# A change to a kernel

A Trainium2 kernel in Tile. Each change is traced through the code before it is run; then its result is given, and at the end why.

## The inputs

From the reference program:

~~~python
D_MODEL = 2048
BATCH = 1
SEQ = 256
DEPTH = 2
N_EVEN = (DEPTH + 1) // 2
N_ODD = DEPTH // 2
BRANCH = D_MODEL
MIX_WIDTH = 2 * BRANCH
A_HEAD_DIM = 128
A_HEADS = BRANCH // A_HEAD_DIM
A_CHUNK = 32
B_GROUPS = 8
B_GROUP_DIM = BRANCH // B_GROUPS
C_CONV = 3
D_HEAD_DIM = 64
D_HEADS = BRANCH // D_HEAD_DIM
D_GROUPS = 4
D_HPG = D_HEADS // D_GROUPS
D_STATE = 128
D_CONV = 3
D_CHUNK = 64
D_XBC = BRANCH + 2 * D_GROUPS * D_STATE
EPS = 1e-6
EV_SIZES = (BRANCH, BRANCH, BRANCH, BRANCH, BRANCH, BRANCH, BRANCH)
OD_SIZES = (BRANCH, BRANCH, BRANCH, BRANCH, BRANCH, D_XBC, 2 * D_HEADS)
EV_COLS = sum(EV_SIZES)
OD_COLS = sum(OD_SIZES)
kernel_name = "hybrid_hgrn2_fnet_shortconv_ssd_encoder"
_drawn_inputs = setup_inputs
def setup_inputs(seed: int = 0) -> dict:
    key = jax.random.key(seed)
    ks = jax.random.split(key, 18)
    f32 = jnp.float32
    nrm = lambda k, shape, s: jax.random.normal(k, shape, f32) * s
    dt_init = jnp.exp(jax.random.uniform(ks[14], (N_ODD, 2, D_HEADS), f32)
                      * (np.log(0.1) - np.log(0.001)) + np.log(0.001))
    return {
        "x": nrm(ks[0], (BATCH, SEQ, D_MODEL), 1.0),
        "norm_w": 1.0 + nrm(ks[1], (DEPTH, D_MODEL), 0.02),
        "final_norm_w": 1.0 + nrm(ks[2], (D_MODEL,), 0.02),
        "ev_w_in": nrm(ks[3], (N_EVEN, D_MODEL, EV_COLS), D_MODEL ** -0.5),
        "ev_w_out": nrm(ks[4], (N_EVEN, MIX_WIDTH, D_MODEL), MIX_WIDTH ** -0.5),
        "hgrn_lb_logits": nrm(ks[5], (DEPTH + 1, BRANCH), 0.1),
        "hgrn_norm_w": 1.0 + nrm(ks[6], (N_EVEN, BRANCH), 0.02),
        "fnet_w": nrm(ks[7], (N_EVEN, B_GROUPS, B_GROUP_DIM, B_GROUP_DIM), B_GROUP_DIM ** -0.5),
        "fnet_b": nrm(ks[8], (N_EVEN, BRANCH), 0.01),
        "od_w_in": nrm(ks[9], (N_ODD, D_MODEL, OD_COLS), D_MODEL ** -0.5),
        "od_w_out": nrm(ks[10], (N_ODD, MIX_WIDTH, D_MODEL), MIX_WIDTH ** -0.5),
        "sconv_w": nrm(ks[11], (N_ODD, C_CONV, BRANCH), C_CONV ** -0.5),
        "ssd_conv_w": nrm(ks[12], (N_ODD, D_CONV, D_XBC), D_CONV ** -0.5),
        "ssd_conv_b": nrm(ks[13], (N_ODD, D_XBC), 0.01),
        "ssd_dt_bias": dt_init + jnp.log(-jnp.expm1(-dt_init)),
        "ssd_a_log": jnp.log(jax.random.uniform(ks[15], (N_ODD, 2, D_HEADS), f32, 1.0, 16.0)),
        "ssd_d": 1.0 + nrm(ks[16], (N_ODD, D_HEADS), 0.1),
        "ssd_norm_w": 1.0 + nrm(ks[17], (N_ODD, BRANCH), 0.02),
    }
def setup_inputs(seed=0):
    import zlib
    import numpy as np
    out = dict(_drawn_inputs(seed))
    spreads = {}
    factors = {'final_norm_w': 7.647,
     'hgrn_norm_w': 5.823,
     'fnet_b': 25.534,
     'ssd_conv_b': 7.334,
     'ssd_norm_w': 19.548}
    for name, (base, spread) in spreads.items():
        noise = np.random.default_rng([zlib.crc32(name.encode()), seed]).standard_normal(out[name].shape)
        drawn = base * np.exp(spread * noise) if base else spread * noise
        out[name] = __import__('jax').numpy.asarray(drawn.astype(out[name].dtype))
    for name, factor in factors.items():
        out[name] = (out[name] * factor).astype(out[name].dtype)
    return out
~~~

## The kernel

This version passes the check below.

~~~python
from contextlib import ExitStack
import numpy as np
import concourse.bass as bass
from concourse import mybir
from concourse._compat import with_exitstack
F32 = mybir.dt.float32
F32R = mybir.dt.float32r
U32 = mybir.dt.uint32
AF = mybir.ActivationFunctionType
ALU = mybir.AluOpType
ADD, SUB, MUL, MIN, MAX = ALU.add, ALU.subtract, ALU.mult, ALU.min, ALU.max
P = 128
D = 2048
L = 256
KT = D // P
EPS = 1e-6
NC, NS = P + 1, P - 1
BIG = 2.0 ** 62
TINY = 2.0 ** -62
PCOL = {}
_n = 0
for _k, _w in (("nw0", 16), ("nw1", 16), ("fnw", 16), ("lb0", 16), ("lb1", 16), ("lb2", 16),
               ("hnw", 16), ("fb", 16), ("sc0", 16), ("sc1", 16), ("sc2", 16), ("cw0", 24),
               ("cw1", 24), ("cw2", 24), ("cb", 24), ("dsk", 16), ("snw", 16), ("f0", 16), ("f128", 16),
               ("dtb", 1), ("alog", 1)):
    PCOL[_k] = _n
    _n += _w
NPAR = -(-_n // 32) * 32
CCOL = {}
_n = 0
for _k, _w in (("ident", 128), ("o2048", 128)):
    CCOL[_k] = _n
    _n += _w
NCON = _n
ACOL = {}
_n = 0
for _k, _w in (("rf", 256), ("rb", 256), ("mf", 128), ("mb", 128), ("ml", 128),
               ("tc", 256), ("cl", 2 * NC), ("sl", 2 * NS)):
    ACOL[_k] = _n
    _n += _w
NACON = _n
def sub(t, off, dims):
    return bass.AP(t.tensor, t.offset + off, [t.ap[0]] + [tuple(d) for d in dims])
@with_exitstack
def encoder_kernel(ctx: ExitStack, tc, xT, xN, w_ev, w_evo, w_od, w_odo, fw, fnr, par, con, acon, tric, outN):
    nc = tc.nc
    V, S, PE = nc.vector, nc.scalar, nc.tensor
    cpool = ctx.enter_context(tc.tile_pool(name="cpool", bufs=1))
    wpool = ctx.enter_context(tc.tile_pool(name="wpool", bufs=1))
    tp = ctx.enter_context(tc.tile_pool(name="tp", bufs=1))
    sp = ctx.enter_context(tc.tile_pool(name="sp", bufs=1))
    ps = ctx.enter_context(tc.tile_pool(name="ps", bufs=1, space=bass.MemoryType.PSUM))
    dpool = ctx.enter_context(tc.tile_pool(name="dpool", bufs=1, space=bass.MemoryType.DRAM))
    S.preload_act_table_set("natural_log_exp_and_others")
    sp.tile([P, 56], F32, tag="fill", name="fill")
    parT = cpool.tile([P, NPAR], F32, tag="par", name="parT")
    conT = cpool.tile([P, NCON], F32, tag="con", name="conT")
    xx = cpool.tile([P, KT, 2, L], F32R, tag="xx", name="xx")
    mm = cpool.tile([P, 2 * KT, 2, L], F32R, tag="mm", name="mm")
    epsT = sp.tile([P, 1], F32, tag="eps", name="epsT")
    x1d = dpool.tile([2, P, D], F32, tag="x1d", name="x1d")
    rd = dpool.tile([64, L], F32, tag="rd", name="rd")
    def pcol(name, i):
        return parT[:, PCOL[name] + i:PCOL[name] + i + 1]
    def ccon(name):
        return conT[:, CCOL[name]:CCOL[name] + 128]
    lpool, N2, NPM = [], 8, 4
    def t1(name, n=L):
        return tp.tile([P, n], F32, tag="t1", name=name, bufs=18)
    def t2(name, shape=(2, L)):
        return lpool[0].tile([P, *shape], F32, tag="t2", name=name, bufs=N2)
    def psum(tag, name, bufs, shape=(512,)):
        return ps.tile([P, *shape], F32, tag=tag, name=name, bufs=bufs)
    def pmain(name):
        return psum("pm", name, NPM)
    def paux(name, shape=(512,)):
        return psum("px", name, 8 - NPM, shape)
    halves = [(src, i, h) for src, n in ((w_ev, 112), (w_evo, 32), (w_od, 105), (w_odo, 32))
              for i in range(n) for h in range(2)]
    n = 2 * (112 + 32)
    halves[n + 1], halves[n + 2] = halves[n + 2], halves[n + 1]
    loaded, ready, waiting = {}, {}, []
    state = {"load": 0, "next": 0, "use": 0}
    HK = KT // 2
    NRAW, NHL, AHEAD = 5, 3, 4
    endp = []
    def load():
        n = state["load"]
        state["load"] = n + 1
        src, i, h = halves[n]
        raw = wpool.tile([P, HK * P], F32, tag=f"raw{n % NRAW}", name=f"raw{n}")
        nc.sync.dma_start(out=raw, in_=src[i][:, h * HK * P:(h + 1) * HK * P])
        loaded[n] = raw
    def fetch():
        n = state["next"]
        state["next"] = n + 1
        if n >= state["load"]:
            load()
        raw = loaded.pop(n)
        kept = n - (len(halves) - 8)
        i = n % NHL if kept < 0 else kept % (2 * NHL)
        pool = wpool if i < NHL else endp[0]
        hi = pool.tile([P, HK * P], F32R, tag=f"hi{i}", name=f"hi{n}")
        lo = pool.tile([P, HK * P], F32R, tag=f"lo{i}", name=f"lo{n}")
        S.activation(hi, raw, AF.Copy)
        V.tensor_tensor(lo, raw, hi.bitcast(F32), SUB)
        ready[n] = (hi, lo)
    def later(n, fn):
        waiting.append((state["use"] + n, len(waiting), fn))
    def due(upto):
        while True:
            now = [w for w in waiting if w is not None and w[0] <= upto]
            if not now:
                return
            w = min(now)
            waiting[w[1]] = None
            w[2]()
    def flush():
        due(1 << 30)
    def half():
        n = state["use"]
        due(n)
        while state["next"] <= min(n + AHEAD, len(halves) - 1):
            fetch()
        state["use"] = n + 1
        return ready.pop(n)
    def gemm_half(out, a, k0, first, last):
        hi, lo = half()
        for k in range(HK):
            PE.matmul(out, lhsT=hi[:, k * P:(k + 1) * P], rhs=a[:, k0 + k].rearrange("p s n -> p (s n)"),
                      start=(first and k == 0), stop=False)
        for k in range(HK):
            PE.matmul(out[:, :L], lhsT=lo[:, k * P:(k + 1) * P], rhs=a[:, k0 + k, 0], start=False,
                      stop=(last and k == HK - 1))
    def gemm(out, a):
        for h in range(2):
            gemm_half(out, a, h * HK, h == 0, h == 1)
    def tproduct(outs, a, k0, n, lag=0):
        def one(b, u, w2, parts):
            for part in parts:
                for k in range(2):
                    for s_ in range(2 - part):
                        PE.matmul(outs[b], lhsT=a[:, k0 + 2 * u + k, s_, b * P:(b + 1) * P],
                                  rhs=w2[part][:, k * 4 * P:(k + 1) * 4 * P],
                                  start=(u == 0 and part == 0 and k == 0 and s_ == 0),
                                  stop=(u == n - 1 and part == 1 and k == 1))
        kept = []
        for u in range(n + lag):
            if u < n:
                kept.append(half())
            if lag:
                for b, v in ((0, u), (1, u - lag)):
                    if 0 <= v < n:
                        one(b, v, kept[v], (0, 1))
            else:
                for part in range(2):
                    for b in range(2):
                        one(b, u, kept[u], (part,))
    def proj(name):
        p = pmain(name)
        gemm(p, xx)
        return p
    def total(name, p):
        u = t1(f"{name}_u")
        S.activation(u, p[:, L:], AF.Copy)
        V.tensor_tensor(u, p[:, :L], u, ADD)
        return u
    def scaled(out, name, p, by):
        n = out.shape[0]
        V.tensor_tensor(out, total(name, p)[:n], by[:n], MUL)
    def split_by(dst, src, w=None):
        if w is None:
            S.activation(dst[:, 0], src, AF.Copy)
            V.tensor_tensor(dst[:, 1], src, dst[:, 0].bitcast(F32), SUB)
        else:
            S.activation(dst[:, 0], src, AF.Copy, scale=w)
            V.scalar_tensor_tensor(dst[:, 1], src, w, dst[:, 0].bitcast(F32), MUL, SUB)
    def rsqrt(name, ms, n):
        pool = tp if n > 8 else sp
        r = pool.tile([P, n], F32, tag=f"rs{n}", name=f"{name}_r", bufs=2)
        t = pool.tile([P, n], F32, tag=f"rs{n}", name=f"{name}_t", bufs=2)
        S.activation(t, ms, AF.Ln, bias=epsT)
        S.activation(r, t, AF.Exp, scale=-0.5)
        V.tensor_tensor(t, r, r, MUL)
        V.scalar_tensor_tensor(t, ms, EPS, t, ADD, MUL)
        V.tensor_scalar(t, t, -0.5, 1.5, MUL, ADD)
        o = pool.tile([P, n], F32, tag=f"{name}_rs", name=f"{name}_rs")
        V.tensor_tensor(o, r, t, MUL)
        return o
    def row_rstd(name, sq):
        p = paux(f"{name}_ms")
        PE.matmul(p[:, :L], lhsT=ccon("o2048"), rhs=sq, start=True, stop=True)
        return rsqrt(name, p[:, :L], L)
    def silu(name, z):
        e = t1(f"{name}_e")
        S.activation(e, z, AF.Exp, scale=-1.0)
        V.tensor_scalar(e, e, BIG, None, MIN)
        S.activation(e, e, AF.Ln, bias=1.0)
        S.activation(e, e, AF.Exp, scale=-1.0)
        V.tensor_tensor(e, e, z, MUL)
        return e
    lay = ExitStack()
    ap_ = lay.enter_context(tc.tile_pool(name="ap", bufs=1))
    lpool.append(ap_)
    nc.sync.dma_start(out=parT, in_=par)
    V.memset(epsT, EPS)
    xcs = []
    for c in range(8):
        if c % 2 == 0:
            load()
        xc = t2(f"x{c}")
        nc.sync.dma_start(out=xc, in_=xT[:, 2 * c:2 * c + 2, :])
        xcs.append(xc)
    for c in range(8):
        if c % 2 == 0:
            fetch()
        for k in range(2):
            split_by(xx[:, 2 * c + k], xcs[c][:, k, :], pcol("nw0", 2 * c + k))
    rs = {}
    def norm0():
        for c in range(8):
            S.activation(xcs[c], xcs[c], AF.Square)
        for n in (4, 2, 1):
            for c in range(n):
                V.tensor_tensor(xcs[c], xcs[c], xcs[c + n], ADD)
        rs["sq"] = t1("sq_x")
        V.tensor_tensor(rs["sq"], xcs[0][:, 0, :], xcs[0][:, 1, :], ADD)
    def norm0b():
        sqs = rs["sq"]
        rs[0] = row_rstd("n0", sqs)
        pt = paux("n0_tok")
        for b in range(2):
            PE.matmul(pt[:, b:b + 1], lhsT=sqs[:, b * P:(b + 1) * P], rhs=ccon("o2048")[:, 0:1],
                      start=True, stop=True)
        rs["tok"] = rsqrt("n0t", pt[:, 0:2], 2)
    later(5, norm0)
    later(8, norm0b)
    with lay:
        acT = ap_.tile([P, NACON], F32, tag="acon", name="acT")
        later(3, lambda: nc.sync.dma_start(out=conT, in_=con))
        later(8, lambda: nc.sync.dma_start(out=acT, in_=acon))
        def ac(name, n):
            return acT[:, ACOL[name]:ACOL[name] + n]
        lbT = sp.tile([P, 16], F32, tag="lb", name="lbT")
        omT = sp.tile([P, 16], F32, tag="om", name="omT")
        g3 = [parT[:, PCOL[f"lb{i}"]:PCOL[f"lb{i}"] + 16] for i in range(3)]
        lbm = sp.tile([P, 16], F32, tag="lbm", name="lbm")
        lbe = sp.tile([P, 3, 16], F32, tag="lbe", name="lbe")
        V.tensor_tensor(lbm, g3[0], g3[1], MAX)
        V.tensor_tensor(lbm, lbm, g3[2], MAX)
        for i in range(3):
            V.tensor_tensor(lbe[:, i, :], g3[i], lbm, SUB)
        S.activation(lbe, lbe, AF.Exp)
        V.tensor_tensor(lbm, lbe[:, 1, :], lbe[:, 2, :], ADD)
        V.tensor_tensor(omT, lbe[:, 0, :], lbm, ADD)
        V.reciprocal(omT, omT)
        V.tensor_tensor(lbT, lbe[:, 0, :], omT, MUL)
        V.tensor_scalar(omT, lbT, -1.0, 1.0, MUL, ADD)
        T1 = [ap_.tile([P, 2, P], F32, tag=f"T1{i}", name=f"T1_{i}") for i in range(2)]
        T2 = [ap_.tile([P, 2, P], F32, tag=f"T2{i}", name=f"T2_{i}") for i in range(2)]
        for t in T1 + T2:
            nc.gpsimd.memset(t, 0.0)
        def hgrn(h, q, Z, v, vo):
            E = t2(f"E{h}")
            S.activation(E, Z, AF.Exp, scale=-1.0)
            V.tensor_scalar(E, E, BIG, None, MIN)
            SG = t2(f"S{h}")
            S.activation(SG, E, AF.Ln, bias=1.0)
            S.activation(SG, SG, AF.Exp, scale=-1.0)
            V.tensor_tensor(E, E, SG, MUL)
            G = t2(f"G{h}")
            S.activation(G, SG, AF.Ln, bias=lbT[:, h:h + 1], scale=omT[:, h:h + 1])
            B = t2(f"B{h}")
            V.tensor_tensor_scan(B[:, 0, :], ac("rf", L), G[:, 0, :], 0.0, MUL, ADD)
            V.tensor_tensor_scan(B[:, 1, ::-1], ac("rb", L)[:, ::-1], G[:, 1, ::-1], 0.0, MUL, ADD)
            DD = t2(f"D{h}")
            V.tensor_tensor(DD.rearrange("p d (c t) -> p d c t", t=64),
                            B.rearrange("p d (c t) -> p d c t", t=64),
                            sub(B, 31, [(257, 2), (64, 4), (0, 64)]), SUB)
            sm = sp.tile([P, 8], F32, tag="sm8", name=f"sm{h}", bufs=2)
            V.tensor_tensor(sm.rearrange("p (d c) -> p d c", d=2), sub(B, 63, [(193, 2), (64, 4)]),
                            sub(B, 31, [(257, 2), (64, 4)]), SUB)
            ar = sp.tile([P, 16], F32, tag="ar", name=f"ar{h}", bufs=2)
            V.tensor_copy(sub(ar, 0, [(2, 2), (1, 2)]), sub(B, 288, [(128, 2), (-193, 2)]))
            V.tensor_copy(sub(ar, 4, [(2, 2), (1, 2)]), sub(sm, 0, [(2, 2), (5, 2)]))
            V.tensor_copy(sub(ar, 9, [(1, 2)]), sub(B, 352, [(-193, 2)]))
            V.tensor_tensor(sub(ar, 8, [(3, 2)]), sub(B, 288, [(-65, 2)]), sub(B, 320, [(-129, 2)]), ADD)
            V.tensor_copy(sub(ar, 13, [(1, 2)]), sub(sm, 1, [(5, 2)]))
            V.tensor_tensor(sub(ar, 12, [(3, 2)]), sub(sm, 0, [(7, 2)]), sub(B, 127, [(257, 2)]), ADD)
            S.activation(ar, ar, AF.Exp)
            DQ = t2(f"DQ{h}")
            S.activation(DQ, DD, AF.Exp)
            S.activation(DD, DD, AF.Exp, scale=-1.0)
            V.tensor_tensor(DQ, DQ, q.unsqueeze(1).to_broadcast([P, 2, L]), MUL)
            V.scalar_tensor_tensor(DD, E, omT[:, h:h + 1], DD, MUL, MUL)
            Q64, K64 = t1(f"q64_{h}"), t1(f"k64_{h}")
            Q28, K28 = t1(f"q28_{h}"), t1(f"k28_{h}")
            for o, src, off, s1, s2, col in ((Q64, DQ, 256, 128, -192, 0), (K64, DD, 0, 128, 320, 4),
                                             (Q28, DQ, 256, -128, 64, 8), (K28, DD, 0, 384, 64, 12)):
                V.tensor_tensor(o.rearrange("p (a b t) -> p a b t", a=2, b=2),
                                sub(src, off, [(s1, 2), (s2, 2), (1, 64)]),
                                sub(ar, col, [(2, 2), (1, 2), (0, 64)]), MUL)
            r = {}
            def scores():
                pa = paux(f"sa{h}", (4, P))
                pb = paux(f"sb{h}", (4, P))
                for b in range(2):
                    c = slice(b * P, (b + 1) * P)
                    PE.matmul(pa[:, b, :], lhsT=DD[:, 0, c], rhs=DQ[:, 0, c], start=True, stop=True)
                    PE.matmul(pa[:, 2 + b, :], lhsT=DD[:, 1, c], rhs=DQ[:, 1, c], start=True, stop=True)
                for b in range(2):
                    c = slice(b * P, (b + 1) * P)
                    n = slice((1 - b) * P, (2 - b) * P)
                    PE.matmul(pb[:, b, :], lhsT=K64[:, c], rhs=Q64[:, c], start=True, stop=True)
                    PE.matmul(pb[:, 3 - b, :], lhsT=K28[:, c], rhs=Q28[:, n], start=True, stop=True)
                a, bb = T1[h % 2], T2[h % 2]
                msk = lambda n: ac(n, P).bitcast(U32).unsqueeze(1).to_broadcast([P, 2, P])
                V.copy_predicated(a, msk("mf"), pa[:, 0:2, :])
                V.copy_predicated(bb, msk("mb"), pa[:, 2:4, :])
                V.copy_predicated(a, msk("ml"), pb[:, 0:2, :])
                ST = t2(f"ST{h}", (4, P))
                S.activation(ST[:, 1:3, :], pb[:, 2:4, :], AF.Copy)
                V.tensor_tensor(ST[:, 0:4:3, :], a, bb, ADD)
                r["ST"] = ST
            def values():
                po = paux(f"po{h}", (2, P))
                for i in range(2):
                    for j in range(2):
                        PE.matmul(po[:, i, :], lhsT=r["ST"][:, 2 * i + j, :], rhs=v[:, j, vo:vo + P],
                                  start=(j == 0), stop=(j == 1))
                ss = sp.tile([P, 2], F32, tag="ss", name=f"ss{h}", bufs=2)
                on = t1(f"on{h}")
                for i in range(2):
                    S.activation(on[:, i * P:(i + 1) * P], po[:, i, :], AF.Square, accum_out=ss[:, i:i + 1])
                S.activation(ss, ss, AF.Ln, bias=epsT, scale=1.0 / P)
                S.activation(ss, ss, AF.Exp, scale=-0.5)
                for i in range(2):
                    S.activation(on[:, i * P:(i + 1) * P], po[:, i, :], AF.Copy, scale=ss[:, i:i + 1])
                r["on"] = on
            def norm():
                pt = paux(f"pt{h}", (2, P))
                for i in range(2):
                    PE.transpose(pt[:, i, :], r["on"][:, i * P:(i + 1) * P], ccon("ident"))
                r["o"] = pt.rearrange("p i n -> p (i n)")
            later(6, scores)
            later(10, values)
            later(12, norm)
            return r
        def evac(name, p):
            z = t1(name)
            scaled(z, name, p, rs[0])
            return z
        def fourier(g, pu):
            fwT = ap_.tile([P, 2, L], F32, tag="fw", name=f"fw{g}", bufs=2)
            nc.sync.dma_start(out=fwT, in_=fw[g])
            fd = sp.tile([P, 2], F32, tag="fd", name=f"fd{g}", bufs=2)
            V.tensor_tensor(fd, parT[:, PCOL["f128"] + 2 * g:PCOL["f128"] + 2 * g + 2],
                            parT[:, PCOL["f0"] + 2 * g:PCOL["f0"] + 2 * g + 2], SUB)
            fwf = t2(f"fwf{g}")
            V.tensor_tensor(fwf[:, 0, :], fwT[:, 0, :], fwT[:, 1, :], ADD)
            V.tensor_tensor(fwf[:, 1, :], fwT[:, 1, :], fwT[:, 0, :], SUB)
            U = t2(f"U{g}")
            for k in range(2):
                scaled(U[:, k, :], f"U{g}_{k}", pu[k], rs[0])
            F = t2(f"F{g}")
            V.tensor_tensor(F[:, 0, :], U[:, 0, :], U[:, 1, :], ADD)
            V.tensor_tensor(F[:, 1, :], U[:, 0, :], U[:, 1, :], SUB)
            tcv = ac("tc", 256)
            clv, slv = ac("cl", 2 * NC).rearrange("p (b n) -> p b n", b=2), ac("sl", 2 * NS).rearrange("p (b n) -> p b n", b=2)
            r = {}
            def channels():
                pp = paux(f"fp{g}", (2, 2, P))
                for lp in range(2):
                    for cp in range(2):
                        PE.matmul(pp[:, lp, cp, :], lhsT=F[:, cp, lp * P:(lp + 1) * P],
                                  rhs=tcv[:, cp * P:(cp + 1) * P], start=True, stop=True)
                Pt = t2(f"fP{g}", (2, 2, 2, 64))
                for lp in range(2):
                    S.activation(Pt[:, lp].rearrange("p h c n -> p c h n"),
                                 pp[:, lp].rearrange("p c (h n) -> p c h n", h=2), AF.Copy)
                r["P"] = Pt
            def positions():
                pm = paux(f"fm{g}")
                for o, n, h, tab, one in ((0, NC, 0, clv, False), (NC, NS, 1, slv, False), (L, NC, 1, clv, True)):
                    for lb in range(2):
                        w = r["P"][:, lb].rearrange("p h c n -> p h (c n)")[:, h, :]
                        if one:
                            w = w[:, 0:1].to_broadcast([P, P])
                        PE.matmul(pm[:, o:o + n], lhsT=w, rhs=tab[:, lb, :], start=(lb == 0), stop=(lb == 1))
                M = t1(f"fM{g}")
                S.activation(M, pm[:, :L], AF.Copy)
                V.memset(M[0:1, NC:L], 0.0)
                y = t2(f"fY{g}")
                for db in range(2):
                    S.activation(y[:, db, 0:NC], pm[:, L:L + NC], AF.Identity, bias=pcol("fb", 2 * g + db),
                                 scale=fd[:, db:db + 1])
                r["M"], r["y"] = M, y
            def mapped():
                M = r["M"]
                py = paux(f"fy{g}", (2, L))
                for db in range(2):
                    d = slice(db * P, (db + 1) * P)
                    PE.matmul(py[:, db, :NC], lhsT=fwf[:, 0, d], rhs=M[:, :NC], start=True, stop=True)
                    PE.matmul(py[:, db, NC:], lhsT=fwf[:, 1, d], rhs=M[:, NC:L], start=True, stop=True)
                y = r["y"]
                V.tensor_tensor(y[:, :, 0:NC], y[:, :, 0:NC], py[:, :, :NC], ADD)
                for db in range(2):
                    r[db] = y[:, db, :]
                V.tensor_tensor(y[:, :, L - 1:P:-1], y[:, :, 1:P], py[:, :, NC:], SUB)
                V.tensor_tensor(y[:, :, 1:P], y[:, :, 1:P], py[:, :, NC:], ADD)
            later(2, channels)
            later(4, positions)
            later(5, mapped)
            return r
        for hp in range(8):
            if hp % 2 == 0:
                pv = [pmain(f"pv{hp}_{b}") for b in range(2)]
                for u in range(8):
                    hi, lo = half()
                    for k in range(2):
                        for b in range(2):
                            for n, (s_, w) in enumerate(((0, hi), (0, lo), (1, hi))):
                                PE.matmul(pv[b], lhsT=xx[:, 2 * u + k, s_, b * P:(b + 1) * P],
                                          rhs=w[:, k * 4 * P:(k + 1) * 4 * P], start=(u == 0 and k == 0 and n == 0),
                                          stop=(u == 7 and k == 1 and n == 2))
                due(state["use"])
                v = ap_.tile([P, 2, 4 * P], F32, tag="v", name=f"v{hp}", bufs=2)
                for b in range(2):
                    V.tensor_scalar(v[:, b, :], pv[b], rs["tok"][:, b:b + 1], None, MUL)
            heads = []
            for i in range(2):
                h = 2 * hp + i
                q = evac(f"q{h}", proj(f"pq{h}"))
                Z = t2(f"Z{h}")
                for d in range(2):
                    scaled(Z[:, d, :], f"Z{h}_{d}", proj(f"pz{h}_{d}"), rs[0])
                heads.append(hgrn(h, q, Z, v, (h % 4) * P))
            four = fourier(hp, [proj(f"pu{hp}_{k}") for k in range(2)])
            def gate_a(h, s, o):
                V.scalar_tensor_tensor(s, s, pcol("hnw", h), o["o"], MUL, MUL)
                split_by(mm[:, h], s)
            def gate_b(n, s, y, k):
                V.tensor_tensor(s, s, y[k], MUL)
                split_by(mm[:, n], s)
            for i in range(2):
                h = 2 * hp + i
                z = evac(f"gz{h}", proj(f"pg{h}"))
                later(2 * i + 2, lambda h=h, s=silu(f"gs{h}", z), o=heads[i]: gate_a(h, s, o))
            for k in range(2):
                z = evac(f"bz{hp}_{k}", proj(f"pbg{hp}_{k}"))
                later(0, lambda n=16 + 2 * hp + k, s=silu(f"bs{hp}_{k}", z), k=k, y=four: gate_b(n, s, y, k))
    flush()
    ss1 = sp.tile([P, 2, 4], F32, tag="ss1", name="ss1")
    ones = cpool.tile([P, P], F32, tag="ones", name="ones")
    nc.gpsimd.memset(ones, 1.0)
    op = ctx.enter_context(tc.tile_pool(name="op", bufs=1))
    def tok(name, bufs=4):
        return op.tile([P, 4 * P], F32, tag="tok", name=name, bufs=bufs)
    def x1_channels(g, x1):
        for j in range(4):
            m = 4 * g + j
            pt = paux(f"x1t{m}", (2, P))
            for b in range(2):
                PE.transpose(pt[:, b, :], x1[b][:, j * P:(j + 1) * P], ccon("ident"))
            split_by(xx[:, m], pt.rearrange("p b n -> p (b n)"), pcol("nw1", m))
    for g in range(4):
        x1 = []
        for b in range(2):
            xr = tok(f"xr{g}_{b}")
            nc.sync.dma_start(out=xr, in_=xN[b, :, g * 4 * P:(g + 1) * 4 * P])
            x1.append(xr)
        po = [pmain(f"o0_{g}_{b}") for b in range(2)]
        tproduct(po, mm, 0, 16)
        for b in range(2):
            V.tensor_tensor(x1[b], x1[b], po[b], ADD)
            nc.sync.dma_start(out=x1d[b, :, g * 4 * P:(g + 1) * 4 * P], in_=x1[b])
            s = tok(f"x1s{g}_{b}", 4)
            S.activation(s, x1[b], AF.Square, accum_out=ss1[:, b, g:g + 1])
        later(2, lambda g=g, x1=x1: x1_channels(g, x1))
    with ExitStack() as lay:
        bp = lay.enter_context(tc.tile_pool(name="bp", bufs=1))
        rs1q = bp.tile([P, L], F32, tag="rs1q", name="rs1q")
        tri = bp.tile([P, 2, P], F32, tag="tri", name="tri")
        nc.sync.dma_start(out=tri, in_=tric)
        def norm1():
            ms = sp.tile([P, 2], F32, tag="ms1", name="ms1")
            V.tensor_reduce(ms, ss1, mybir.AxisListType.X, ADD)
            V.tensor_scalar(ms, ms, 1.0 / D, None, MUL)
            r = rsqrt("n1", ms, 2)
            dia = t1("dia")
            for b in range(2):
                V.tensor_scalar(dia[:, b * P:(b + 1) * P], ccon("ident"), r[:, b:b + 1], None, MUL)
            rs["dia"] = dia
        def norm1b():
            p = paux("n1_bc")
            PE.matmul(p[:, :L], lhsT=ones, rhs=rs["dia"], start=True, stop=True)
            rs[1] = bp.tile([P, L], F32, tag="rs1", name="rs1")
            S.activation(rs[1], p[:, :L], AF.Copy)
            V.tensor_tensor(rs1q, rs[1], rs[1], MUL)
        later(1, norm1)
        later(3, norm1b)
        NPADS = 3
        pads = [sp.tile([P, L + 2], F32, tag=f"pad{i}", name=f"pad{i}") for i in range(NPADS)]
        for t in pads:
            nc.gpsimd.memset(sub(t, 0, [(L + 1, 2)]), 0.0)
        npad = [0]
        def pad():
            npad[0] += 1
            return pads[npad[0] % NPADS]
        def conv(name, pd, w, j, bias=None):
            y = t1(name)
            if bias is None:
                S.activation(y, pd[:, 1:L + 1], AF.Copy, scale=pcol(w + "1", j))
            else:
                S.activation(y, pd[:, 1:L + 1], AF.Identity, scale=pcol(w + "1", j), bias=bias)
            V.scalar_tensor_tensor(y, pd[:, 0:L], pcol(w + "0", j), y, MUL, ADD)
            V.scalar_tensor_tensor(y, pd[:, 2:L + 2], pcol(w + "2", j), y, MUL, ADD)
            return y
        def xbc(name, j, p=None):
            pd = pad()
            scaled(pd[:, 1:L + 1], f"p{name}", proj(f"p{name}") if p is None else p, rs[1])
            y = conv(name, pd, "cw", j, bias=pcol("cb", j))
            s = silu(f"{name}s", y)
            return s
        H2 = 64
        dtp, first_b = pmain("pdt"), pmain("pB0")
        for h in range(2):
            for out in (dtp, first_b):
                gemm_half(out, xx, h * HK, h == 0, h == 1)
        xd, ee, rr, r2, dt, la, sc, rw = [t1(f"dt_{n}")[:H2] for n in ("x", "e", "r", "r2", "dt", "la", "sc", "rw")]
        aneg = sp.tile([H2, 1], F32, tag="aneg", name="aneg")
        on = ones[:H2]
        nc.gpsimd.memset(rw, 0.0)
        def steps_a():
            V.tensor_scalar(xd, xd, parT[:H2, PCOL["dtb"]:PCOL["dtb"] + 1], None, ADD)
            V.tensor_scalar(ee, xd, -1.0, None, MUL)
            V.tensor_tensor(ee, ee, xd, MIN)
            S.activation(ee, ee, AF.Exp)
            S.activation(aneg, parT[:H2, PCOL["alog"]:PCOL["alog"] + 1], AF.Exp)
            V.tensor_scalar(rr, ee, 2.0, None, ADD)
            V.reciprocal(rr, rr)
            V.tensor_tensor(rr, rr, ee, MUL)
            V.tensor_tensor(r2, rr, rr, MUL)
            V.tensor_scalar(ee, r2, 2.0 / 17, 2.0 / 15, MUL, ADD)
        def steps_b(ns):
            for n in ns:
                V.tensor_tensor(ee, ee, r2, MUL)
                V.tensor_scalar(ee, ee, 2.0 / n, None, ADD)
        def steps_c():
            V.tensor_tensor(ee, ee, rr, MUL)
            V.scalar_tensor_tensor(dt, xd, 0.0, ee, MAX, ADD)
            V.tensor_scalar(la, dt, aneg, -1.0, MUL, MUL)
            V.tensor_tensor_scan(sc[:, P:L], on, la[:, P:L], 0.0, MUL, ADD)
            V.tensor_tensor_scan(sc[:, P - 1::-1], on, la[:, P - 1::-1], 0.0, MUL, ADD)
            V.tensor_copy(rw[:32, P:L], sc[:32, P:L])
            V.tensor_scalar(rw[:32, 0:P - 1], sc[:32, 1:P], -1.0, None, MUL)
            V.tensor_scalar(rw[32:H2, P + 1:L], sc[32:H2, P:L - 1], -1.0, None, MUL)
            V.tensor_copy(rw[32:H2, 0:P], sc[32:H2, 0:P])
            nc.sync.dma_start(out=rd, in_=rw)
        scaled(xd, "dt", dtp, rs[1])
        DT = 14
        later(DT - 8, steps_a)
        for i, ns in enumerate(((13,), (11, 9), (7, 5), (3, 1))):
            later(DT - 6 + i, lambda ns=ns: steps_b(ns))
        later(DT, steps_c)
        ldt = bp.tile([P, 2, H2], F32, tag="ldt", name="ldt")
        bj = bp.tile([P, 2, H2], F32, tag="bj", name="bj")
        def steps():
            pr = paux("dt_t", (2, 2, H2))
            for b in range(2):
                c = slice(b * P, (b + 1) * P)
                PE.transpose(pr[:, 0, b, :], rw[:, c], ccon("ident")[:H2, :H2])
                PE.transpose(pr[:, 1, b, :], dt[:, c], ccon("ident")[:H2, :H2])
            V.tensor_scalar(ldt, pr[:, 1, :, :], TINY, None, MAX)
            S.activation(ldt, ldt, AF.Ln)
            V.tensor_tensor(bj, ldt, pr[:, 0, :, :], SUB)
        later(DT + 4, steps)
        sqd = bp.tile([P, L], F32, tag="sqd", name="sqd")
        def ssd_pair(t, cb, xs):
            r = {}
            def weights():
                px = paux(f"xt{t}", (2, P))
                for b in range(2):
                    PE.transpose(px[:, b, :], xs[:, b * P:(b + 1) * P], ccon("ident"))
                xj = t1(f"xj{t}")
                S.activation(xj, px.rearrange("p b n -> p (b n)"), AF.Copy)
                r["x"] = xj
                for i in range(2):
                    h = 2 * t + i
                    ab = bp.tile([P, 2, L], F32, tag="ab", name=f"ab{h}", bufs=4)
                    for d in range(2):
                        nc.sync.dma_start(out=ab[:, d, :], in_=rd[32 * d + h:32 * d + h + 1, :].partition_broadcast(P))
                    e = bp.tile([P, 768], F32, tag="e3", name=f"e{h}", bufs=4)
                    for o, n, src, b, d in ((0, 256, ab[:, 0, :], 0, 0), (256, 256, ab[:, 1, :], 1, 1),
                                            (512, 128, ab[:, 1, 0:P], 0, 1), (640, 128, ab[:, 0, P:L], 1, 0)):
                        c = 32 * d + h
                        V.tensor_scalar(e[:, o:o + n], src, bj[:, b, c:c + 1], ldt[:, b, c:c + 1], ADD, MIN)
                    S.activation(e, e, AF.Exp)
                    V.tensor_tensor(e, e, cb, MUL)
                    dg = sub(e, 0, [(384, 2), (1, P)])
                    V.tensor_tensor(dg, dg, e[:, 512:768].rearrange("p (b n) -> p b n", b=2), ADD)
                    r[i] = e
            def outputs():
                py = paux(f"py{t}")
                for i in range(2):
                    for b in range(2):
                        PE.matmul(py[64 * i:64 * i + 64, :L], lhsT=r["x"][:, b * P + 64 * i:b * P + 64 * i + 64],
                                  rhs=r[i][:, b * L:(b + 1) * L], start=(b == 0), stop=(b == 1))
                V.scalar_tensor_tensor(xs, xs, pcol("dsk", t), py[:, :L], MUL, ADD)
                V.tensor_tensor(xs, xs, r["z"], MUL)
                s = t1(f"ysq{t}")
                S.activation(s, xs, AF.Square)
                if t == 0:
                    V.tensor_copy(sqd, s)
                else:
                    V.tensor_tensor(sqd, sqd, s, ADD)
                split_by(mm[:, KT + t], xs, pcol("snw", t))
            later(6, weights)
            later(11, outputs)
            return r
        def gconv(t):
            ci = t1(f"ci{t}")
            scaled(ci, f"pci{t}", proj(f"pci{t}"), rs1q)
            pd = pad()
            scaled(pd[:, 1:L + 1], f"pcc{t}", proj(f"pcc{t}"), ci)
            y = conv(f"cv{t}", pd, "sc", t)
            b_ = t1(f"cb_{t}")
            scaled(b_, f"pcb{t}", proj(f"pcb{t}"), rs[1])
            V.tensor_tensor(y, y, b_, MUL)
            z = t1(f"cz{t}")
            scaled(z, f"pcg{t}", proj(f"pcg{t}"), rs[1])
            s = silu(f"cs{t}", z)
            V.tensor_tensor(s, s, y, MUL)
            split_by(mm[:, t], s)
        for g in range(4):
            Bt = xbc(f"B{g}", 16 + g, first_b if g == 0 else None)
            Ct = xbc(f"C{g}", 20 + g)
            cb = bp.tile([P, 768], F32, tag="cb", name=f"cb{g}", bufs=2)
            def products(g=g, Bt=Bt, Ct=Ct, cb=cb):
                pc = [paux(f"cb{g}_{b}") for b in range(2)]
                for b in range(2):
                    PE.matmul(pc[b][:, :L], lhsT=Bt[:, b * P:(b + 1) * P], rhs=Ct, start=True, stop=True)
                for o, b, c, m in ((0, 0, 0, 0), (128, 0, P, None), (256, 1, 0, None), (384, 1, P, 1),
                                   (512, 0, 0, 1), (640, 1, P, 0)):
                    if m is None:
                        S.activation(cb[:, o:o + P], pc[b][:, c:c + P], AF.Copy)
                    else:
                        V.tensor_tensor(cb[:, o:o + P], pc[b][:, c:c + P], tri[:, m, :], MUL)
            later(4, products)
            for t in range(4 * g, 4 * g + 4):
                if t == 0:
                    gconv(t)
                xs = xbc(f"x{t}", t)
                pair = ssd_pair(t, cb, xs)
                z = t1(f"z{t}")
                scaled(z, f"pz{t}", proj(f"pz{t}"), rs[1])
                pair["z"] = silu(f"zs{t}", z)
                if t > 0:
                    gconv(t)
        flush()
        pt = paux("nd_tok")
        for b in range(2):
            PE.matmul(pt[:, b:b + 1], lhsT=sqd[:, b * P:(b + 1) * P], rhs=ccon("o2048")[:, 0:1], start=True, stop=True)
        rsd = rsqrt("nd", pt[:, 0:2], 2)
    fin = ctx.enter_context(tc.tile_pool(name="fin", bufs=1))
    xf = cpool.tile([P, KT, 2, L], F32, tag="xx", name="xf").rearrange("p a b c -> p (a b c)")
    x2, fnT = xf[:, :2 * D].rearrange("p (b n) -> p b n", b=2), xf[:, 2 * D:3 * D]
    nc.sync.dma_start(out=fnT, in_=fnr.partition_broadcast(P))
    endp.append(fin)
    ss2 = sp.tile([P, 2, 4], F32, tag="ss2", name="ss2")
    cols = lambda g: slice(g * 4 * P, (g + 1) * 4 * P)
    def close(g, b):
        v = x2[:, b, cols(g)]
        V.tensor_tensor(v, v, pC[b], ADD)
        s = tok(f"x2s{g}_{b}")
        S.activation(s, v, AF.Square, accum_out=ss2[:, b, g:g + 1])
        if g < 3:
            V.tensor_tensor(v, v, fnT[:, cols(g)], MUL)
            return
        ms = sp.tile([P, 1], F32, tag="ms2", name=f"ms2_{b}", bufs=2)
        V.tensor_reduce(ms, ss2[:, b, :], mybir.AxisListType.X, ADD)
        V.tensor_scalar(ms, ms, 1.0 / D, None, MUL)
        r = rsqrt(f"n2_{b}", ms, 1)
        V.scalar_tensor_tensor(v, v, r, fnT[:, cols(3)], MUL, MUL)
        nc.sync.dma_start(out=outN[b, :, cols(3)], in_=v)
        for e in range(3):
            w = x2[:, b, cols(e)]
            if e == 1:
                V.tensor_scalar(w, w, r, None, MUL)
            else:
                S.activation(w, w, AF.Copy, scale=r)
            nc.sync.dma_start(out=outN[b, :, cols(e)], in_=w)
    for g in range(4):
        pD = [pmain(f"oD{g}_{b}") for b in range(2)]
        pC = [pmain(f"oC{g}_{b}") for b in range(2)]
        for b in range(2):
            nc.sync.dma_start(out=x2[:, b, cols(g)], in_=x1d[b, :, cols(g)])
        tproduct(pD, mm, KT, 8)
        for b in range(2):
            v = x2[:, b, cols(g)]
            V.scalar_tensor_tensor(v, pD[b], rsd[:, b:b + 1], v, MUL, ADD)
        tproduct(pC, mm, 0, 8, lag=3 if g == 3 else 0)
        for b in range(2):
            close(g, b)
def cols_tile(w):
    K, N = w.shape
    return np.ascontiguousarray(w.reshape(K // P, P, N // P, P).transpose(2, 1, 0, 3)).reshape(N // P, P, K)
def constants():
    con = np.zeros((P, NCON), np.float32)
    i = np.arange(P)
    con[:, CCOL["ident"]:CCOL["ident"] + P] = np.eye(P)
    con[:, CCOL["o2048"]:CCOL["o2048"] + P] = 1.0 / D
    tri = np.ascontiguousarray(np.stack([i[:, None] <= i[None, :], i[:, None] >= i[None, :]], axis=1)
                               .astype(np.float32))
    ac = np.zeros((P, NACON), np.float32)
    t = np.arange(L)
    ac[:, ACOL["rf"]:ACOL["rf"] + L] = t % 64 != 0
    ac[:, ACOL["rb"]:ACOL["rb"] + L] = t % 64 != 63
    same = (i[:, None] // 64) == (i[None, :] // 64)
    ac[:, ACOL["mf"]:ACOL["mf"] + P] = same & (i[:, None] <= i[None, :])
    ac[:, ACOL["mb"]:ACOL["mb"] + P] = same & (i[:, None] >= i[None, :])
    ac[:, ACOL["ml"]:ACOL["ml"] + P] = ~same
    m = np.arange(P)
    ang = lambda f: 2 * np.pi * ((m[:, None] * np.asarray(f)[None, :]) % L) / L
    ev, od = np.arange(0, P, 2), np.arange(1, P, 2)
    ce, se, alt = np.cos(ang(ev)), np.sin(ang(ev)), (-1.0) ** m
    ce[:, 0], se[:, 0] = (1 + alt) / 2, (alt - 1) / 2
    put = lambda n, v: ac.__setitem__((slice(None), slice(ACOL[n], ACOL[n] + v.shape[1])), v / 16)
    put("tc", np.concatenate([ce, se, np.cos(ang(od)), np.sin(ang(od))], axis=1))
    pos = lambda lb, f: 2 * np.pi * (((m + lb * P)[:, None] * f[None, :]) % L) / L
    put("cl", np.concatenate([np.cos(pos(lb, np.arange(0, NC))) for lb in range(2)], axis=1))
    put("sl", np.concatenate([np.sin(pos(lb, np.arange(1, P))) for lb in range(2)], axis=1))
    return con, ac, tri
def kernel(**inputs):
    import concourse.bacc as _bacc
    import concourse.tile as _tile
    from concourse.bass_utils import run_bass_kernel_spmd as _run
    a = {k: np.asarray(v) for k, v in inputs.items()}
    col = lambda v: np.ascontiguousarray(v.reshape(-1, P).T)
    padc = lambda v: np.concatenate([v.reshape(-1), np.zeros(P - v.size, v.dtype)]).reshape(P, 1)
    xT = np.ascontiguousarray(a["x"][0].T.reshape(KT, P, L).transpose(1, 0, 2))
    sc, cw, lb = a["sconv_w"][0], a["ssd_conv_w"][0], a["hgrn_lb_logits"]
    par = np.concatenate(
        [col(a["norm_w"][0]), col(a["norm_w"][1]), col(a["final_norm_w"]), col(lb[0]), col(lb[1]), col(lb[2]),
         col(a["hgrn_norm_w"][0]), col(a["fnet_b"][0]), col(sc[0]), col(sc[1]), col(sc[2]), col(cw[0]),
         col(cw[1]), col(cw[2]), col(a["ssd_conv_b"][0]), col(np.repeat(a["ssd_d"][0], 64)),
         col(a["ssd_norm_w"][0]), col(a["fnet_w"][0][:, 0]), col(a["fnet_w"][0][:, P]), padc(a["ssd_dt_bias"]), padc(a["ssd_a_log"])], axis=1)
    par = np.pad(par, ((0, 0), (0, NPAR - par.shape[1])))
    w = a["ev_w_in"][0]
    B = cols_tile(w)
    q, i_, ff, fb, g, u, bg = (B[16 * n:16 * n + 16] for n in range(7))
    ev = []
    for hp in range(8):
        if hp % 2 == 0:
            v = w[:, D + 256 * hp:D + 256 * hp + 512].reshape(4, 4, P, 512).transpose(0, 2, 1, 3).reshape(4, P, D)
            ev += list(v)
        for h in (2 * hp, 2 * hp + 1):
            ev += [q[h], ff[h], fb[h]]
        ev += [u[2 * hp], u[2 * hp + 1], g[2 * hp], g[2 * hp + 1], bg[2 * hp], bg[2 * hp + 1]]
    w_ev = np.stack(ev)
    w = a["od_w_in"][0]
    B = cols_tile(np.concatenate([w, np.zeros((D, 64), w.dtype)], axis=1))
    ci, cb, cc, cg, z, xs = (B[16 * n:16 * n + 16] for n in range(6))
    bm, cm, dt = B[96:100], B[100:104], B[104]
    od = [dt]
    for g in range(4):
        od += [bm[g], cm[g]]
        for t in range(4 * g, 4 * g + 4):
            c = [ci[t], cc[t], cb[t], cg[t]]
            od += c + [xs[t], z[t]] if t == 0 else [xs[t], z[t]] + c
    w_od = np.stack(od)
    def outs(w, order):
        B = w.reshape(2, 4, 4, P, 4, 512).transpose(4, 0, 1, 3, 2, 5)[:, order]
        return np.ascontiguousarray(B).reshape(2 * KT, P, D)
    w_evo = outs(a["ev_w_out"][0], [0, 1])
    w_odo = outs(a["od_w_out"][0], [1, 0])
    lo_ = np.concatenate([np.arange(0, P, 2), np.arange(1, P, 2)])
    hi_ = np.where(lo_ == 0, P, L - lo_)
    fwr = np.ascontiguousarray(np.stack([a["fnet_w"][0][:, lo_], a["fnet_w"][0][:, hi_]], axis=2))
    con, acon, tric = constants()
    xN = np.ascontiguousarray(a["x"][0].reshape(2, P, D))
    fnr = np.ascontiguousarray(a["final_norm_w"].reshape(1, D))
    host = {"xT": xT, "xN": xN, "w_ev": w_ev, "w_evo": w_evo, "w_od": w_od, "w_odo": w_odo,
            "fw": fwr, "fnr": fnr, "par": par, "con": con, "acon": acon, "tric": tric}
    nc = _bacc.Bacc("TRN2", target_bir_lowering=False, num_devices=1)
    arrays, args = {}, []
    for name, v in host.items():
        arrays[f"in_{name}"] = v
        args.append(nc.dram_tensor(f"in_{name}", v.shape, mybir.dt.from_np(v.dtype), kind="ExternalInput").ap())
    args.append(nc.dram_tensor("out_0", (2, P, D), F32, kind="ExternalOutput").ap())
    with _tile.TileContext(nc) as tc:
        encoder_kernel(tc, *args)
    r = _run(nc, [arrays], core_ids=[0])
    o = r.results[0]["out_0"]
    return np.ascontiguousarray(o).reshape(1, L, D)
~~~

## The check

Each version is built for the chip and then run in the instruction-level simulator with its race detector on. The run must end, and the outputs must be finite and agree with the reference within bounds. A version can fail by a data race, a semaphore race, a deadlock, NaN or inf, wrong values, a read of memory that it has not written, or a refusal by the build. The simulator fills memory that was never written with NaN and refuses most reads of bytes that still belong to an earlier tile. Tile gives a tile its slot at its first write; tiles of one tag take their slots in the order in which the code first writes them, while other ready work may be reordered; a deadlock over slots is found when the kernel is built.

## Change 1, to the kernel above

~~~diff
--- before.py
+++ after.py
@@ -34,7 +34,7 @@
 NCON = _n
 ACOL = {}
 _n = 0
-for _k, _w in (("rf", 256), ("rb", 256), ("mf", 128), ("mb", 128), ("ml", 128),
+for _k, _w in (("rf", 256), ("rb", 256), ("mf", 128), ("mb", 128),
                ("tc", 256), ("cl", 2 * NC), ("sl", 2 * NS)):
     ACOL[_k] = _n
     _n += _w
@@ -303,23 +303,27 @@
             r = {}
             def scores():
                 pa = paux(f"sa{h}", (4, P))
-                pb = paux(f"sb{h}", (4, P))
+                pb = paux(f"sb{h}", (2, P))
                 for b in range(2):
-                    c = slice(b * P, (b + 1) * P)
-                    PE.matmul(pa[:, b, :], lhsT=DD[:, 0, c], rhs=DQ[:, 0, c], start=True, stop=True)
-                    PE.matmul(pa[:, 2 + b, :], lhsT=DD[:, 1, c], rhs=DQ[:, 1, c], start=True, stop=True)
+                    for slot, k, q_, other in ((b, DD[:, 0, :], DQ[:, 0, :], 0), (b, K64, Q64, 1),
+                                               (2 + b, DD[:, 1, :], DQ[:, 1, :], 0)):
+                        for i in range(2):
+                            j = i ^ other
+                            PE.matmul(pa[64 * i:64 * i + 64, slot, 64 * j:64 * j + 64],
+                                      lhsT=k[:, b * P + 64 * i:b * P + 64 * i + 64],
+                                      rhs=q_[:, b * P + 64 * j:b * P + 64 * j + 64], start=True, stop=True)
                 for b in range(2):
                     c = slice(b * P, (b + 1) * P)
                     n = slice((1 - b) * P, (2 - b) * P)
-                    PE.matmul(pb[:, b, :], lhsT=K64[:, c], rhs=Q64[:, c], start=True, stop=True)
-                    PE.matmul(pb[:, 3 - b, :], lhsT=K28[:, c], rhs=Q28[:, n], start=True, stop=True)
+                    PE.matmul(pb[:, 1 - b, :], lhsT=K28[:, c], rhs=Q28[:, n], start=True, stop=True)
                 a, bb = T1[h % 2], T2[h % 2]
                 msk = lambda n: ac(n, P).bitcast(U32).unsqueeze(1).to_broadcast([P, 2, P])
                 V.copy_predicated(a, msk("mf"), pa[:, 0:2, :])
-                V.copy_predicated(bb, msk("mb"), pa[:, 2:4, :])
-                V.copy_predicated(a, msk("ml"), pb[:, 0:2, :])
+                for i in range(2):
+                    c = slice(64 * i, 64 * i + 64)
+                    V.copy_predicated(bb[c, :, c], msk("mb")[c, :, c], pa[c, 2:4, c])
                 ST = t2(f"ST{h}", (4, P))
-                S.activation(ST[:, 1:3, :], pb[:, 2:4, :], AF.Copy)
+                S.activation(ST[:, 1:3, :], pb[:, 0:2, :], AF.Copy)
                 V.tensor_tensor(ST[:, 0:4:3, :], a, bb, ADD)
                 r["ST"] = ST
             def values():
@@ -343,8 +347,8 @@
                     PE.transpose(pt[:, i, :], r["on"][:, i * P:(i + 1) * P], ccon("ident"))
                 r["o"] = pt.rearrange("p i n -> p (i n)")
             later(6, scores)
-            later(10, values)
-            later(12, norm)
+            later(10 if h % 2 else 12, values)
+            later(12 if h % 2 else 16, norm)
             return r
         def evac(name, p):
             z = t1(name)
@@ -409,8 +413,8 @@
                 V.tensor_tensor(y[:, :, L - 1:P:-1], y[:, :, 1:P], py[:, :, NC:], SUB)
                 V.tensor_tensor(y[:, :, 1:P], y[:, :, 1:P], py[:, :, NC:], ADD)
             later(2, channels)
-            later(4, positions)
-            later(5, mapped)
+            later(6, positions)
+            later(8, mapped)
             return r
         for hp in range(8):
             if hp % 2 == 0:
@@ -445,10 +449,10 @@
             for i in range(2):
                 h = 2 * hp + i
                 z = evac(f"gz{h}", proj(f"pg{h}"))
-                later(2 * i + 2, lambda h=h, s=silu(f"gs{h}", z), o=heads[i]: gate_a(h, s, o))
+                later(4, lambda h=h, s=silu(f"gs{h}", z), o=heads[i]: gate_a(h, s, o))
             for k in range(2):
                 z = evac(f"bz{hp}_{k}", proj(f"pbg{hp}_{k}"))
-                later(0, lambda n=16 + 2 * hp + k, s=silu(f"bs{hp}_{k}", z), k=k, y=four: gate_b(n, s, y, k))
+                later(2 - 2 * k, lambda n=16 + 2 * hp + k, s=silu(f"bs{hp}_{k}", z), k=k, y=four: gate_b(n, s, y, k))
     flush()
     ss1 = sp.tile([P, 2, 4], F32, tag="ss1", name="ss1")
     ones = cpool.tile([P, P], F32, tag="ones", name="ones")
@@ -717,9 +721,8 @@
     ac[:, ACOL["rf"]:ACOL["rf"] + L] = t % 64 != 0
     ac[:, ACOL["rb"]:ACOL["rb"] + L] = t % 64 != 63
     same = (i[:, None] // 64) == (i[None, :] // 64)
-    ac[:, ACOL["mf"]:ACOL["mf"] + P] = same & (i[:, None] <= i[None, :])
+    ac[:, ACOL["mf"]:ACOL["mf"] + P] = ~same | (i[:, None] <= i[None, :])
     ac[:, ACOL["mb"]:ACOL["mb"] + P] = same & (i[:, None] >= i[None, :])
-    ac[:, ACOL["ml"]:ACOL["ml"] + P] = ~same
     m = np.arange(P)
     ang = lambda f: 2 * np.pi * ((m[:, None] * np.asarray(f)[None, :]) % L) / L
     ev, od = np.arange(0, P, 2), np.arange(1, P, 2)
~~~

### Trace

1. Hunks in order.
- `ml` leaves `ACOL`; `NACON` shrinks by 128 columns.
- `scores`: `pb` becomes (2, P). `pa` takes twelve 64×64 matmuls. The `ml` copy goes, the `mb` copy is split by partition half, and `ST[:, 1:3]` reads `pb[:, 0:2]`.
- `values` and `norm` delays now depend on the parity of h.
- `positions` 4→6, `mapped` 5→8.
- `gate_a` delay 4; `gate_b` delay 2−2k.
- `constants`: `mf` gains `~same`, `ml` removed.

2. Is every `pa` byte that is read also written? For each b, slot b gets i=0,1 with j=i (`other` 0, DD·DQ) and j=i^1 (`other` 1, K64·Q64), so all four 64×64 blocks. Slots 2+b get only j=i. The new copy reads `pa[c, 2:4, c]`, exactly those blocks. `out[s,t]` keeps the old orientation: partitions from `k` columns b·P+64i, columns from `q_` columns b·P+64j. The new `mf` is triangular on diagonal blocks and 1 elsewhere, so `a` equals the old `mf` copy followed by the `ml` copy. The off-diagonal blocks of `bb` stay at the memset 0. `ac("ml")` has no reader left.

3. PSUM flags and operands. Each matmul has `start=True, stop=True`. The Trainium skill, "PSUM — Partial Sum Buffer", states that the first flag clears bits and not data, so earlier blocks survive. K is 128 on every matmul, so there is one row tile; outputs start at partition 0 or 64. For i=1 `bb`, mask and `pa` all start at partition 64. `pb[:, 1-b]` maps old slot 3−b to 1−b, and `ST[:, 1:3]` receives the same two blocks. `pb` still takes one `px` slot.

4. Timeline. Let U be `state["use"]` at the first q projection of an hp; each `proj` uses two halves; `due(n)` runs at the start of `half()` n.
- `hgrn(h0)` at U+6: scores U+12, values U+18, norm U+22.
- `hgrn(h1)` at U+12: scores U+18, values U+22, norm U+24.
- pu0, pu1 use halves U+12..15; `fourier` at U+16: channels U+18, positions U+22, mapped U+24.
- g0 ends U+18, gate_a0 at U+22; g1 ends U+20, gate_a1 at U+24.
- bg0 ends U+22, gate_b0 at U+24; bg1 ends U+24, gate_b1 at U+24.

Ties break by registration index. U+18: values0, scores1, channels. U+22: norm0, values1, positions, gate_a0. U+24: norm1, mapped, gate_a1, gate_b0, gate_b1. Each of `r["ST"]`, `r["on"]`, `r["o"]`, `r["P"]`, `r["M"]`, `y[k]` is set before its reader. U+24 is the first half of the next hp; for hp=7 `flush()` runs in the same order, before `op` is opened.

5. `px`, 4 slots. Order: pa0, pb0, po0, pa1, pb1, pp, pt0, po1, pm, pt1, py. `pt0` is read by gate_a0 after po1 and pm: three live. `pt1` is read by gate_a1 after py: two live. All other tiles are read inside their own closure. No shortage here.

6. `pm`, 4 slots. For odd hp ending, `pv` of the next hp are first written after `due(U+24)`, which only uses `px`. Unchanged demand. `v` has 2 slots and its last reader moves to U+22, inside the same hp.

7. `t2`, `N2 = 8`. Can a write need a ninth slot whose release comes later in its own stream?
- hp=0 start: eight `xcs` are freed by `norm0` at use 5, before Z0 at U+4 = 20.
- Head 0: Z, E, S, G, B, D, DQ, 7 tiles. After `hgrn` only D0 and DQ0 stay, until U+12.
- Head 1: Z1 makes 3 live; E1 4; Z1 is dead after `S.activation(E, Z, ...)`; S1, G1, then S1 dead; B1, G1 dead; D1; B1's readers (`ar`) precede DQ1. A handful live, and even with none released the count is 2+7 = 9 only at DQ1, which can take Z1's slot. This part is as before the change.
- U+12: ST0 written; D0, DQ0 released. Live: D1, DQ1, ST0.
- U+16: fwf, U, F: 6 live, then U dead: 5.
- U+18: values0 frees ST0; ST1 in, D1 and DQ1 out; fP in, F out. Live: fwf, ST1, fP.
- U+22: ST1 out, fY in, fP out. U+24: fwf and fY out.

The peak is 6 in the changed region. Nothing carries into the next hp.

8. `t1`, 18 slots, counted in code order.
- Head 0 leaves Q64, K64, Q28, K28 (4) until U+12; q0 dies in `hgrn`. Head 1 adds q1, one `u`, then four more: about 10 at most, with `sq_x` already dead since use 8.
- U+12 frees four. `U_u` tiles are transient.
- g0 at use U+18: u, z, e; s0 stays. Live: four of head 1 plus s0.
- U+18: on0 in, four out. Live: s0, on0.
- s1 at U+20, bs0 at U+22: 4 live, plus transients u and z.
- U+22: on0 out, on1 and fM in, s0 out. bs1 added: s1, bs0, on1, fM, bs1.
- U+24 frees all.

If slots rotated strictly, would a lifetime span 18 allocations? Q64 of head 0 to its release: 4 + 2 + 2 + 4 = 12. Q64 of head 1 to U+18: 4 + 2 + 3, plus on0, 10. Both fit. For `t2`, D0 is followed by DQ0 and seven tiles of head 1 before U+12; that timing of `later(6, scores)` is untouched, and slots come from a free pool. ST0 is followed by fwf, U, F before release; fwf by U, F, ST1, fP, fY: within 8.

9. Small tags with 2 slots. `fw` is read at once; `fd` is read at U+22 of the same hp; `ss` alternates within `values`. `T1[h%2]`, `T2[h%2]` are written and read inside one `scores`. `mm[:, h]` is written by U+24 at the latest, and hp=7 is flushed before `tproduct`.

10. Values once more. Masked entries inside diagonal blocks were computed before as well; the cross-chunk DD·DQ products are no longer formed, so no new overflow arises. `mf` entries are 1.0 or 0.0, nonzero as U32 where needed; `~same | (...)` on booleans has the right grouping. The Trainium skill does not say how `copy_predicated` treats a sliced broadcast mask; its access pattern is partition step, (0, 2), (1, 64), matching the shape [64, 2, 64] of both other operands.

11. Weighing. No unwritten read, name error or slot shortage was found. The riskiest new access is `V.copy_predicated(a, msk("mf"), pa[:, 0:2, :])`, closed by the `(b, K64, Q64, 1)` entry that fills the off-diagonal blocks; next is the read `pa[c, 2:4, c]`, closed by j=i for slot 2+b. A slot deadlock or a build refusal on the sliced copy remains a small possibility. The version is expected to pass.

Verdict before the run: it passes the check (chance of passing: 88 in 100).

### Result

The version passed the check. It also gave the right result on a Trainium2 chip.

## Why change 1 passed

A near version read memory that it had not written, or went out of bounds:

~~~text
RuntimeError: Attempt to read data for psum tensor sa0_746 (id: 12) accessed memory that's partially uninitialized
~~~

From that version to this one:

~~~diff
--- before.py
+++ after.py
@@ -320,5 +320,7 @@
                 msk = lambda n: ac(n, P).bitcast(U32).unsqueeze(1).to_broadcast([P, 2, P])
                 V.copy_predicated(a, msk("mf"), pa[:, 0:2, :])
-                V.copy_predicated(bb, msk("mb"), pa[:, 2:4, :])
+                for i in range(2):
+                    c = slice(64 * i, 64 * i + 64)
+                    V.copy_predicated(bb[c, :, c], msk("mb")[c, :, c], pa[c, 2:4, c])
                 ST = t2(f"ST{h}", (4, P))
                 S.activation(ST[:, 1:3, :], pb[:, 0:2, :], AF.Copy)
~~~

The weak place is the backward score slots of `pa`. The new loop entry `(2 + b, DD[:, 1, :], DQ[:, 1, :], 0)` has `other` 0, so j = i, and slots 2 and 3 receive only their two diagonal 64×64 blocks. The off-diagonal blocks get no matmul; of the twelve, eight fill slots 0 and 1 completely and four fill half of slots 2 and 3.

The near version kept `V.copy_predicated(bb, msk("mb"), pa[:, 2:4, :])`, whose access pattern spans the unwritten blocks. The message names `sa0`, the `pa` of head 0, as partially uninitialized; it does not name the instruction, but this copy is the only line that differs. The deciding rule comes from the message and the check: a read is refused over its whole access pattern, even where `mb` is zero. In the original kernel the same line was protected by full 128×128 matmuls into `pa[:, 2 + b, :]`.

This version reads `pa[c, 2:4, c]` with `c = slice(64 * i, 64 * i + 64)`, exactly the written blocks. The rest of `bb` keeps the zero from `nc.gpsimd.memset(t, 0.0)`. On a chip the near version's mask would likely discard the stale elements; not run.

The trace in hindsight. Step 2 decided it: it matched `pa[c, 2:4, c]` to the j = i writes and showed slots 0 and 1 filled by `(b, K64, Q64, 1)`.

The counts of step 8 hold. "4 + 2 + 2 + 4 = 12": from `q64` of head 0 to its release there are 4, then `q1` and its `u`, two `Z` `u` tiles, and head 1's four, 12, as stated; `fwf` "by U, F, ST1, fP, fY" holds, and `Q64` of head 1 "4 + 2 + 3, plus on0" gives 10, also as stated. Two side remarks are false. Step 7 writes "U+4 = 20" for hp=0: `pv` uses eight halves, so U is 8 and U+4 is 12, which is still after `norm0` at use 5. Step 6 says that the last reader of `v` "moves to U+22": for odd h `values` keeps `later(10, ...)`, so that reader was at U+22 before the change too. Neither affects the verdict.

The result settles the doubts of steps 10 and 11: the sliced mask built and ran, also on the chip, and no slot deadlock arose.

To carry over. When a full-tile matmul into PSUM is replaced by block matmuls, list the blocks written and check each later read's whole access pattern against them, predicated copies included, since a zero mask does not excuse the read in the simulator.
